# A change to a kernel

A Trainium2 kernel in raw Bass. Each change is traced through the code before it is run; then its result is given, and at the end why.

## The inputs

From the reference program:

~~~python
D_MODEL = 1024
BATCH = 1
SEQ = 256
DEPTH = 2
GRID_W = 64
CTX_LEN = 256
HEAD_DIM = 64
ROPE_THETA = 10000.0
EPS = 1e-6
NEG = -1e30
N_MOD = 6
A_HEADS = 8
A_KV_HEADS = 2
A_BLOCK = 128
A_WINDOW = 128
B_HEADS = 8
NA_ROWS = 8
NA_COLS = 16
C_HEADS = 4
C_DK = 128
C_DV = 256
C_GATE_RANK = 16
C_GATE_TAU = 16.0
C_CHUNK = 64
PEER_HEADS = 8
PEER_NKEYS = 128
PEER_EXPERTS = PEER_NKEYS * PEER_NKEYS
PEER_QDIM = 256
PEER_HALF = PEER_QDIM // 2
PEER_TOPK = 16
PEER_BLOCK = 128
A_Q = A_HEADS * HEAD_DIM
A_KV = A_KV_HEADS * HEAD_DIM
B_W = B_HEADS * HEAD_DIM
C_K = C_HEADS * C_DK
C_V = C_HEADS * C_DV
KV_SPLITS = (A_KV, A_KV, B_W, B_W, C_K, C_V, 2 * C_GATE_RANK)
Q_SPLITS = (A_Q, B_W, C_K, C_V, 3 * D_MODEL)
N_KV_COLS = sum(KV_SPLITS)
IN_WIDTH = N_KV_COLS + sum(Q_SPLITS)
kernel_name = 'hybrid_dit_parallel_mixers_peer'
_drawn_inputs = setup_inputs
def setup_inputs(seed: int = 0) -> dict:
    key = jax.random.key(seed)
    ks = iter(jax.random.split(key, 40))
    def nrm(shape, scale):
        return jax.random.normal(next(ks), shape, jnp.float32) * scale
    D, Ly = D_MODEL, DEPTH
    return {
        'x': nrm((BATCH, SEQ, D), 1.0),
        'c': nrm((BATCH, D), 1.0),
        'ctx': nrm((BATCH, CTX_LEN, D), 1.0),
        'c_ctx': nrm((D,), 1.0),
        'w_mod': nrm((Ly, D, N_MOD * D), 0.5 * D ** -0.5),
        'b_mod': nrm((Ly, N_MOD * D), 0.02),
        'norm1': 1.0 + nrm((Ly, D), 0.05),
        'norm2': 1.0 + nrm((Ly, D), 0.05),
        'w_in': nrm((Ly, D, IN_WIDTH), D ** -0.5),
        'qn_a': 1.0 + nrm((Ly, HEAD_DIM), 0.05),
        'kn_a': 1.0 + nrm((Ly, HEAD_DIM), 0.05),
        'sink_a': nrm((Ly, A_HEADS), 0.5),
        'qn_b': 1.0 + nrm((Ly, HEAD_DIM), 0.05),
        'kn_b': 1.0 + nrm((Ly, HEAD_DIM), 0.05),
        'rpb_b': nrm((Ly, B_HEADS, 2 * NA_ROWS - 1, 2 * NA_COLS - 1), 0.1),
        'wa2_f': nrm((Ly, C_GATE_RANK, C_K), C_GATE_RANK ** -0.5),
        'ba_f': nrm((Ly, C_K), 0.1),
        'wa2_b': nrm((Ly, C_GATE_RANK, C_K), C_GATE_RANK ** -0.5),
        'ba_b': nrm((Ly, C_K), 0.1),
        'gn_c': 1.0 + nrm((Ly, C_DV), 0.05),
        'w_oa': nrm((Ly, A_Q, D), A_Q ** -0.5),
        'w_ob': nrm((Ly, B_W, D), B_W ** -0.5),
        'w_oc': nrm((Ly, C_V, D), C_V ** -0.5),
        'w_out': nrm((Ly, D, D), D ** -0.5),
        'w_pq': nrm((Ly, D, PEER_HEADS * PEER_QDIM), D ** -0.5),
        'pq_g': 1.0 + nrm((Ly, PEER_HALF), 0.05),
        'sub_keys': nrm((Ly, PEER_HEADS, 2, PEER_NKEYS, PEER_HALF), PEER_HALF ** -0.5),
        'peer_u': nrm((Ly, PEER_EXPERTS, D), D ** -0.5),
        'peer_v': nrm((Ly, PEER_EXPERTS, D), 0.5),
    }
def setup_inputs(seed=0):
    import zlib
    import numpy as np
    out = dict(_drawn_inputs(seed))
    spreads = {}
    factors = {'qn_a': 8.0,
     'kn_a': 8.0,
     'sink_a': 8.0,
     'qn_b': 8.0,
     'kn_b': 8.0,
     'rpb_b': 25.275,
     'ba_f': 5.478,
     'ba_b': 5.874,
     'gn_c': 4.322}
    for name, (base, spread) in spreads.items():
        noise = np.random.default_rng([zlib.crc32(name.encode()), seed]).standard_normal(out[name].shape)
        drawn = base * np.exp(spread * noise) if base else spread * noise
        out[name] = jnp.asarray(drawn.astype(out[name].dtype))
    for name, factor in factors.items():
        out[name] = (out[name] * factor).astype(out[name].dtype)
    return out
~~~

## The kernel

This version passes the check below. Parts that the changes do not touch are left out, as marked.

~~~python
from contextlib import ExitStack
import numpy as np
import concourse.bass as bass
from concourse import mybir
FP = mybir.dt.float32
I32 = mybir.dt.int32
U32 = mybir.dt.uint32
ALU = mybir.AluOpType
ACT = mybir.ActivationFunctionType
AX = mybir.AxisListType
P = 128
D = 1024
# ... lines 13 to 15 left out
NT = (SEQ + CTX) // P
LT = SEQ // P
GRID_W, NA_COLS = 64, 16
HD = 64
NEG = -1e30
EPS = 1e-6
CDK, CDV, CH = 128, 256, 4
TAU = 16.0
E_KEYS, E_HEADS, TOPK = 128, 8, 16
NEXP = E_KEYS * E_KEYS
PK = E_HEADS * TOPK
RING = 3
SLOT = 4096
# ... lines 29 to 35 stand in the diff
O_KC, O_VC, O_AC = 1280, 1792, 2816
O_QA, O_QB, O_QC, O_RC, O_G = 2848, 3360, 3872, 4384, 5408
KINDS = ["mod", "norm1", "attnA", "attnB", "gla0", "gla1", "merge", "norm2", "pick", "expert"]
# ... lines 39 to 44 stand in the diff
    units = []
    def add(run, name, cols, groups, engine):
        units.append(dict(run=run, name=name, layer=RUNS[run][1], cols=cols, groups=groups, engine=engine))
    for r, (kind, l) in enumerate(RUNS):
        nq = q_tiles(l)
        if kind == "attnA":
            add(r, "w_in", (O_KA, 256), NT, "act")
            add(r, "w_in", (O_QA, 512), nq, "act")
        elif kind == "attnB":
            add(r, "w_in", (O_KB, 512), NT, "act")
            add(r, "w_in", (O_QB, 512), nq, "act")
            add(r, "w_in", (O_VB, 512), NT, "act")
        elif kind in ("gla0", "gla1"):
            hp = int(kind[-1])
            add(r, "w_in", (O_AC, 32), 2, "act")
            add(r, "w_in", (O_KC + 256 * hp, 256), 2, "act")
            add(r, "w_in", (O_QC + 256 * hp, 256), 2, "act")
            add(r, "w_in", (O_VC + 512 * hp, 512), NT, "act")
            add(r, "w_in", (O_RC + 512 * hp, 512), nq, "act")
        elif kind == "merge":
            for br, name in enumerate(("w_oa", "w_ob", "w_oc")):
                for quarter in range(4):
                    add(r, name, (256 * quarter, 256), 4, "mix")
                    units[-1]["gate_col"] = O_G + D * br + 256 * quarter
            for half in range(2):
                add(r, "w_out", (512 * half, 512), nq, "dve")
        elif kind == "pick":
            add(r, "sub_keys", (0, 0), 4, "dve")
            for n in range(4):
                add(r, "w_pq", (512 * n, 512), 4, "act")
# ... lines 75 to 81 left out
def count_groups():
# ... lines 83 to 90 left out
    for n, u in enumerate(UNITS):
        u["free_after"] = u["first"] + u["groups"]
# ... lines 93 to 96 left out
RUN_UNITS = [[n for n, u in enumerate(UNITS) if u["run"] == r and u["name"] != "w_mod"] for r in range(len(RUNS))]
RUN_MODS = [[n for n, u in enumerate(UNITS) if u["run"] == r and u["name"] == "w_mod"] for r in range(len(RUNS))]
# ... lines 99 to 101 left out
def signals(r):
    kind, l = RUNS[r]
    nq = q_tiles(l)
    na = len(ATT_UNITS[l])
    if kind == "mod":
        return dict(mod_small=1 if l == 0 else 0, mod_cols=1, mod_sig=1, mod_act_in=1)
    if kind in ("norm1", "norm2"):
        n = NT if kind == "norm1" else nq
        back = 2 * n if kind == "norm2" else 0
        return dict(norm_sq=1, norm_var=1, norm_std=1, norm_x=n, norm_T=2 * n + back, norm_h=2 * n, norm_tok=back)
    if kind in ("attnA", "attnB"):
        nbias = 4 * LT if kind == "attnB" else 0
        return dict(bias_turned=nbias, bias_ready=nbias, prep_var=NT, prep_std=NT, prep_qk=NT, qk_T=NT + nq, qk_copied=NT + nq,
                    scores=na, score_max=na, probs=na, probs_T=na, probs_copied=na, heads_out=nq,
                    heads_normed=nq, heads_T=nq, heads_copied=nq)
    if kind in ("gla0", "gla1"):
        return dict(gla_z=4, gla_soft=4, gla_zfree=4, gla_ready=1,
                    gla_diff=2 + LEVELS, gla_exp=4 + LEVELS, gla_fac=4 + LEVELS, gla_sg=nq,
                    gla_kT=6, gla_kcopied=6, gla_upd=6, gla_state=6,
                    gla_att=LEVELS + 1, gla_attfree=LEVELS + 1,
                    gla_o=nq, gla_osq=nq, gla_ovar=nq, gla_ostd=nq, gla_oy=nq, gla_oT=nq, gla_ocopied=nq)
# ... lines 123 to 134 stand in the diff
    bases, now = [], {}
    for r in range(len(RUNS)):
        bases.append(dict(now))
        for name, n in signals(r).items():
            now[name] = now.get(name, 0) + n
    return bases, now
BASES, TOTALS = signal_bases()
def backbone(nc, t, out):
    ctx = ExitStack()
    with ctx:
        def sb(name, shape, dt=FP):
            return ctx.enter_context(nc.sbuf_tensor(name, shape, dt))
        x_sb = sb("x_sb", [P, NT, D])
        hT = sb("hT", [P, KC, NT * P])
# ... lines 149 to 154 left out
        iota = sb("iota", [P, TOPK])
# ... lines 156 to 177 left out
        bank = [ctx.enter_context(nc.psum_tensor(f"bank{i}", [P, 512], FP)) for i in range(8)]
# ... lines 179 to 183 left out
        row_in = [ctx.enter_context(nc.semaphore(f"row_in{i}")) for i in range(GB)]
        S = sems
# ... lines 186 to 270 left out
        def arena_merge():
            a = carve()
            return dict(y=a(KC * NT * P).rearrange("p (k t) -> p k t", k=KC),
# ... lines 274 to 277 left out
        def junk_and_diag(z):
            return dict(junk=z.rearrange("p (b d) -> p b d", b=2),
                        diag=z[:, 0:DB * P].rearrange("p (b t) -> p b t", b=DB))
        def arena_peer():
            a = carve()
            tok, idx, gval, rstd = a(NT * D), a(NT * PK), a(NT * PK), a(64)
            rows = a(GB * D)
            return dict(tok=tok.rearrange("p (t d) -> p t d", t=NT),
                        idx=idx.bitcast(I32).rearrange("p (t k) -> p t k", t=NT),
                        gval=gval.rearrange("p (t k) -> p t k", t=NT), rstd=rstd,
                        rows=rows.rearrange("p (b d) -> p b d", b=GB),
# ... lines 289 to 294 stand in the diff
                        stage=a(16).bitcast(I32),
                        s=oT[:, :, :].rearrange("p c (g n) -> p (c g) n", n=P)
                        .rearrange("p (t g) n -> p t g n", t=NT),
                        hot=hT[:, 0:4, :].rearrange("p c (m j) -> p (c m) j", j=TOPK),
                        cand=hT[:, 4:8, :].rearrange("p c (h m) -> p (c h) m", h=2),
                        tv=a(PK), tp=a(PK).bitcast(U32), gs=a(8),
                        ie=a(2 * PK).rearrange("p (w k) -> p w k", w=2),
                        sv=a(256).rearrange("p (g k) -> p g k", g=16),
                        si=a(256).bitcast(U32).rearrange("p (g k) -> p g k", g=16),
                        k12=a(256).bitcast(U32).rearrange("p (w k) -> p w k", w=2),
                        k12f=a(256).rearrange("p (w k) -> p w k", w=2))
        block = ctx.enter_context(nc.Block())
        def arena_in_count(r):
            return sum({"attnA": 1, "attnB": 17, "gla0": 5, "gla1": 5}.get(kind, 0) for kind, _ in RUNS[:r + 1])
# ... lines 309 to 312 left out
        def _(sp):
            for name, dst in (("ident", ident[:, :]), ("turn", turn[:, :]), ("iota", iota[:, :]),
# ... lines 315 to 338 left out
        def _(pool):
            arena_loads = [0]
            for r, (kind, l) in enumerate(RUNS):
# ... lines 342 to 347 left out
                elif kind == "attnA":
                    pool.dma_start(arena_attn(0)["mask"], t["mask_a"]).then_inc(S["arena_in"], 16)
                elif kind == "attnB":
                    a = arena_attn(1)
                    pool.dma_start(a["mask"], t["mask_b"]).then_inc(S["arena_in"], 16)
                    for qr in range(SEQ // GRID_W):
                        for kr in range(SEQ // GRID_W):
                            src = bass.AP(t["rpb_b"].tensor, l * 8 * 465 + (7 + kr - qr) * 31 + NA_COLS - GRID_W,
# ... lines 356 to 359 left out
                elif kind in ("gla0", "gla1"):
# ... lines 361 to 365 left out
                    for d, name in enumerate(("wa2_f", "wa2_b")):
                        pool.dma_start(g["w2"][:, d, :], t[name][l][:, 256 * hp:256 * (hp + 1)])\
                            .then_inc(S["arena_in"], 16)
                elif kind == "expert":
                    e = arena_peer()
                    nq = q_tiles(l)
# ... lines 372 to 395 stand in the diff
            def open_group(n, j):
                if j == 0:
                    pe.wait_ge(ring_in[n % RING], UNITS[n]["loaded"])
                g = UNITS[n]["first"] + j
                if g >= 4:
# ... lines 401 to 403 left out
            def tokens_major(n, w, tiles):
                sv = slot_view(n)
                for i in range(tiles):
                    b = open_group(n, i)
                    for k in range(KC):
                        m = nc.tensor.matmul(b[:, 0:w], hT[:, k, P * i:P * (i + 1)], sv[:, k, 0:w],
# ... lines 410 to 417 left out
            def mod_turn(n):
                pe.wait_ge(S["evac_act"], GROUPS[UNITS[n]["first"]][1])
# ... lines 420 to 431 left out
            def features_major(n, j, c0, w, src, tokens):
                sv = slot_view(n)
# ... lines 434 to 438 left out
            for r, (kind, l) in enumerate(RUNS):
# ... lines 440 to 479 left out
                elif kind in ("attnA", "attnB"):
# ... lines 481 to 511 left out
                    def scores(u):
                        i, h = ATT_UNITS[l][u]
                        half, qc = (h // 4, h % 4) if br == 0 else (h % 2, h // 2)
                        kch = 0 if br == 0 else qc
                        lo = 0 if i < LT else SEQ
                        rows = slice(HD * half, HD * (half + 1))
# ... lines 518 to 562 left out
                elif kind in ("gla0", "gla1"):
# ... lines 564 to 569 left out
                    for d in range(2):
                        pe.wait_ge(S["evac_act"], GROUPS[UNITS[ua]["first"] + 1][1])
# ... lines 572 to 594 left out
                    for n, (d, s) in enumerate(steps):
# ... lines 596 to 599 left out
                        if n == 0:
                            pe.wait_ge(S["evac_act"], GROUPS[UNITS[uv]["first"] + NT - 1][1])
# ... lines 602 to 651 left out
                elif kind == "merge":
# ... lines 653 to 667 left out
                    pe.wait_ge(S["evac_dve"], GROUPS[UNITS[n_last]["first"] + 3][1])
                    for n in u:
                        sv = slot_view(n)
# ... lines 671 to 676 left out
                elif kind == "pick":
                    a = arena_peer()
                    us, upq = units[0], units[1:]
                    sv = slot_view(us)
# ... lines 681 to 686 left out
                    def score(gr):
                        n, j = upq[gr // 4], gr % 4
                        pe.wait_ge(S["evac_act"], GROUPS[UNITS[n]["first"] + j][1])
                        if gr == 0:
                            pe.wait_ge(S["evac_dve"], GROUPS[UNITS[us]["first"] + 3][1])
                            pe.wait_ge(S["gate_copied"], at("gate_copied", 4))
                        if gr >= 3:
                            pe.wait_ge(S["pk_scopied"], at("pk_scopied", gr - 2))
# ... lines 695 to 701 left out
                        last.then_inc(S["pk_score"], 1)
# ... lines 703 to 708 left out
                elif kind == "expert":
                    e = arena_peer()
                    if l == 0:
                        pe.sem_inc(S["ex_sums"], DB)
                    used0 = BASES[r].get("ex_used", 0)
                    for i in range(nq):
# ... lines 715 to 717 left out
                        with pe.Fori(0, PK // 16) as it:
                            for n in range(16):
                                s = n % GB
                                pe.wait_ge(row_in[s], it * 32 + 16 * (used0 // GB + (2 * i + 1) * (PK // GB) + n // GB + 1))
                                pe.wait_ge(S["ex_diag"], it * 16 + at("ex_diag", i * PK + n + 1))
# ... lines 723 to 732 left out
        def _(act):
            chain = [0]
            def link(ins):
                chain[0] += 1
                ins.then_inc(S["act_chain"], 1)
                act.wait_ge(S["act_chain"], chain[0])
            def wait_group(n, j):
                act.wait_ge(S["group_done"], UNITS[n]["first"] + j + 1)
# ... lines 741 to 768 left out
            for r, (kind, l) in enumerate(RUNS):
# ... lines 770 to 782 left out
                elif kind in ("norm1", "norm2"):
# ... lines 784 to 792 left out
                    nc.scalar.activation(small[:, 8:8 + n], small[:, 4:4 + n], ACT.Sqrt).then_inc(S["norm_std"], 1)
# ... lines 794 to 798 left out
                elif kind in ("attnA", "attnB"):
# ... lines 800 to 815 left out
                    for i in range(NT):
                        act.wait_ge(S["prep_var"], at("prep_var", i + 1))
                        nh = (kw + (512 if i < nq else 0)) // HD
                        nc.scalar.activation(a["ss"][:, i, 0:nh], a["ss"][:, i, 0:nh], ACT.Sqrt).then_inc(S["prep_std"], 1)
# ... lines 820 to 859 left out
                elif kind in ("gla0", "gla1"):
# ... lines 861 to 932 left out
                    for i in range(nq):
                        act.wait_ge(S["gla_ovar"], at("gla_ovar", i + 1))
                        nc.scalar.activation(g["ss"][:, 8 + 2 * i:10 + 2 * i], g["ss"][:, 8 + 2 * i:10 + 2 * i],
                                             ACT.Sqrt).then_inc(S["gla_ostd"], 1)
# ... lines 937 to 944 left out
                elif kind == "merge":
# ... lines 946 to 948 left out
                    for q, n in enumerate(u):
# ... lines 950 to 952 left out
                        for c in range(2):
                            b = wait_group(n, 2 * c)
                            if m >= 2:
                                act.wait_ge(S["evac_dve"], GROUPS[UNITS[u[(m - 2) // 2]]["first"] + 2 * ((m - 2) % 2) + 1][1])
# ... lines 957 to 959 left out
                elif kind == "pick":
                    a = arena_peer()
                    if l + 1 < DEPTH:
                        small_loads(l + 1)
                    gate_diag(a["gdiag"], 5)
                    for gr in range(16):
                        b = wait_group(units[1 + gr // 4], gr % 4)
                        if gr >= 2:
# ... lines 968 to 981 stand in the diff
                        with act.Fori(0, PK // 16) as it:
                            for n in range(16):
                                act.wait_ge(S["ex_sums"], it * 16 + at("ex_sums", i * PK + n + 1))
                                act.sem_inc(S["diags_granted"], 1)
# ... lines 986 to 995 stand in the diff
            for z, val, _ in rows:
                last = v.max(val[:, 0:8], z)
            link(last)
            for z, val, place in rows:
                v.max_index(place[:, 0:8], val[:, 0:8], z)
            for z, val, _ in rows:
                last = v.match_replace(z, val[:, 0:8], z, -3.0e38)
            link(last)
            for z, val, _ in rows:
                last = v.max(val[:, 8:16], z)
            link(last)
            for z, val, place in rows:
                last = v.max_index(place[:, 8:16], val[:, 8:16], z)
            link(last)
        @block.vector
        def _(dve):
            chain = [0]
            v = nc.vector
            def link(ins):
                chain[0] += 1
                ins.then_inc(S["dve_chain"], 1)
                dve.wait_ge(S["dve_chain"], chain[0])
            def signal(ins, name, at, n):
                ins.then_inc(S[name], 1)
                dve.wait_ge(S[name], at(name, n))
            def wait_group(n, j):
                dve.wait_ge(S["group_done"], UNITS[n]["first"] + j + 1)
                return group_bank(n, j)
            def evac_count(n, j):
                return GROUPS[UNITS[n]["first"] + j][1]
            def mod_finish(k0, k1):
                last = v.tensor_tensor(mod_col[:, k0:k1, :, :].rearrange("p i k s -> p (i k) s"),
                                       mod_raw[:, KC * k0:KC * k1, :],
                                       par_col[:, 48 + KC * k0:48 + KC * k1].unsqueeze(2)
                                       .broadcast_to([P, KC * (k1 - k0), 2]), ALU.add)
                link(last)
                w = 0 if k0 == 0 else 1
# ... lines 1033 to 1077 stand in the diff
                nq_tok = nq * P
                units = RUN_UNITS[r]
                meet_before(dve, r)
                if kind == "mod":
                    m = arena_mod()
                    dve.wait_ge(S["mod_sig"], at("mod_sig", 1))
                    v.tensor_copy(par_col[:, :], bank[4][:, 0:96])
                    v.tensor_tensor(c_col[:, :, :], bank[4][:, 32:48].rearrange("p (s k) -> p s k", s=2),
                                    m["sig"].rearrange("p (s k) -> p s k", s=2), ALU.mult)\
# ... lines 1087 to 1092 left out
                elif kind in ("norm1", "norm2"):
# ... lines 1094 to 1097 left out
                    v.tensor_scalar(small[:, 4:4 + n], small[:, 0:n], 1.0 / D, EPS, ALU.mult, ALU.add)\
                        .then_inc(S["norm_var"], 1)
                    dve.wait_ge(S["norm_std"], at("norm_std", 1))
                    link(v.reciprocal(small[:, 12:12 + n], small[:, 8:8 + n]))
                    def normalise(i):
                        if i >= 2:
                            dve.wait_ge(S["norm_T"], at("norm_T", 2 * i - 2))
                        v.tensor_scalar(a["xn"][:, i % 2, :], x_sb[:, i, :], small[:, 12 + i:13 + i], None, ALU.mult)\
# ... lines 1106 to 1121 left out
                elif kind in ("attnA", "attnB"):
# ... lines 1123 to 1125 left out
                    for i in range(NT):
                        w = kw + (512 if i < nq else 0)
                        nh = w // HD
# ... lines 1129 to 1145 left out
                    for i in range(NT):
                        w = kw + (512 if i < nq else 0)
                        nh = w // HD
# ... lines 1149 to 1204 left out
                elif kind in ("gla0", "gla1"):
# ... lines 1206 to 1222 left out
                        last = v.tensor_tensor_scan(g["P"][d], g["reset"], g["P"][d], 0.0, ALU.mult, ALU.add)
# ... lines 1224 to 1259 left out
                            last = v.tensor_copy(g["S"][d][:, 0, :, :], b[:, :].rearrange("p (h v) -> p h v", h=2))
# ... lines 1261 to 1263 left out
                                last = v.scalar_tensor_tensor(out=g["S"][d][:, s, hh, :], in0=g["S"][d][:, s - 1, hh, :],
                                                              scalar=g["dec"][:, d, i, hh:hh + 1],
                                                              in1=b[:, CDV * hh:CDV * (hh + 1)],
                                                              op0=ALU.mult, op1=ALU.add)
# ... lines 1268 to 1293 left out
                    for i in range(nq):
                        dve.wait_ge(S["gla_osq"], at("gla_osq", i + 1))
                        v.tensor_scalar(g["ss"][:, 8 + 2 * i:10 + 2 * i], g["ss"][:, 2 * i:2 * i + 2], 1.0 / CDV, EPS,
                                        ALU.mult, ALU.add).then_inc(S["gla_ovar"], 1)
                    for i in range(nq):
# ... lines 1299 to 1311 left out
                        v.tensor_tensor(y, y, g["sg"][:, i % 2, :], ALU.mult).then_inc(S["gla_oy"], 1)
                elif kind == "merge":
# ... lines 1314 to 1317 left out
                    for q, n in enumerate(gates):
                        for c in range(2):
# ... lines 1320 to 1323 left out
                            if q < 4:
                                v.tensor_tensor(y, b[:, 0:nq_tok], sg, ALU.mult).then_inc(S["evac_dve"], 1)
                            else:
                                link(v.tensor_tensor(tmp, b[:, 0:nq_tok], sg, ALU.mult))
                                v.tensor_tensor(y, y, tmp, ALU.add).then_inc(S["evac_dve"], 1)
# ... lines 1329 to 1334 left out
                    for half, n in enumerate(units[-2:]):
                        cols = slice(512 * half, 512 * (half + 1))
                        for i in range(nq):
                            b = wait_group(n, i)
                            tmp = a["tmp"][:, i % 2, :]
                            link(v.tensor_tensor(tmp, b[:, :], a["gb"][:, 0 if i < LT else 1, cols], ALU.mult))
                            v.tensor_tensor(x_sb[:, i, cols], x_sb[:, i, cols], tmp, ALU.add).then_inc(S["evac_dve"], 1)
                elif kind == "pick":
                    a = arena_peer()
                    for j in range(4):
                        b = wait_group(units[0], j)
                        v.tensor_scalar(a["skT"][:, 4 * j:4 * j + 4, :], b[:, :].rearrange("p (g n) -> p g n", g=4),
                                        par_col[:, 24:25], None, ALU.mult).then_inc(S["evac_dve"], 1)
                    for s in range(4):
                        dve.wait_ge(S["gate_b"], at("gate_b", s + 1))
                        v.tensor_copy(a["gb"][:, s // 2, 512 * (s % 2):512 * (s % 2) + 512], bank[4 + s][:, :])\
                            .then_inc(S["gate_copied"], 1)
                    for gr in range(16):
                        dve.wait_ge(S["pk_score"], at("pk_score", gr + 1))
# ... lines 1354 to 1369 stand in the diff
                        for n in range(GB):
                            v.memset(e["acc"][:, P * n:P * (n + 1)], 0.0).then_inc(S["ex_used"], 1)
                    used0 = BASES[r].get("ex_used", 0)
                    rows0 = used0 // GB
                    for i in range(nq):
                        for table in range(2):
# ... lines 1376 to 1383 stand in the diff
                                                     ALU.mult))
# ... lines 1385 to 1391 stand in the diff
                                        dve.wait_ge(S["ex_used"], it * 16 + (used0 + GB + ps * PK + n))
                                        if table == 0:
                                            dve.wait_ge(row_in[s], it * 32 + 16 * (rows0 + ps * (PK // GB) + n // GB + 1))
                                            v.scalar_tensor_tensor(
                                                out=e["junk"][:, n % 2, :], in0=e["rows"][:, s, :], scalar=1.0,
                                                in1=e["tok"][:, i, :], op0=ALU.mult, op1=ALU.mult,
                                                accum_out=e["dots"][:, bass.ds(it * 16 + n, 1)]).then_inc(S["ex_used"], 1)
                                        else:
                                            dve.wait_ge(S["ex_sums"], it * 16 + at("ex_sums", DB + i * PK + n + 1))
                                            v.scalar_tensor_tensor(
# ... lines 1402 to 1409 stand in the diff
                        v.tensor_tensor(e["acc"][:, 0:HALF], bank[i % 2][:, :], gate[:, 0:HALF], ALU.mult)
                        link(v.tensor_tensor(e["acc"][:, HALF:D], e["acc"][:, HALF:D], gate[:, HALF:D], ALU.mult))
                        link(v.tensor_tensor(x_sb[:, i, :], x_sb[:, i, :], e["acc"], ALU.add))
                dve.drain().then_inc(S["phase_end"], 1)
def shape_constants():
# ... lines 1415 to 1418 left out
    ang = np.concatenate([row * inv, row * inv, col * inv, col * inv], axis=-1).astype(np.float32)
# ... lines 1420 to 1435 left out
    return dict(ident=np.eye(P, dtype=np.float32), turn=turn, cos=tiles(np.cos(ang)), sin=tiles(np.sin(ang) * sign),
                mask_a=tiles(mask_a), mask_b=tiles(mask_b), lvl=lvl, diag2=2.0 * np.eye(P, dtype=np.float32),
                reset=reset.reshape(P, -1),
                iota=np.tile(np.arange(TOPK, dtype=np.float32), (P, 1)))
# ... lines 1440 to 1454 left out
~~~

## The check

Each version is built for the chip and then run in the instruction-level simulator with its race detector on. The run must end, and the outputs must be finite and agree with the reference within bounds. A version can fail by a data race, a semaphore race, a deadlock, NaN or inf, wrong values, a read of memory that it has not written, or a refusal by the build. The simulator fills memory that was never written with NaN and refuses most reads of bytes that still belong to an earlier tile.

## Change 1, to the kernel above

~~~diff
--- before.py
+++ after.py
@@ -29,7 +29,6 @@
 LEVELS = 7
 GB = 8
 DB = 4
-STRETCHES = [((0, 2), (2, 4), (4, 6), (6, 8)), ((0, 1), (1, 2), (2, 3), (3, 5), (5, 6), (6, 8))]
 HALF = D // 2
 PADW = P + 1
 O_KA, O_VA, O_KB, O_VB = 0, 128, 256, 768
@@ -39,6 +38,15 @@
 RUNS = [(kind, l) for l in range(DEPTH) for kind in KINDS]
 MOD_AT = {("mod", 0): (0, range(0, 4)), ("gla0", 0): (0, range(4, 12)), ("gla1", 0): (1, range(0, 4)),
           ("gla0", 1): (1, range(4, 12))}
+def stretches(i, table, nq):
+    ahead = (i + 1, 0, 0) if i + 1 < nq else None
+    if table == 0:
+        if i == 0:
+            return [(k, k + 1, (0, 1, k)) for k in range(4)] + [(4, 8, ahead)]
+        return [(0, 8, ahead)]
+    if ahead is None:
+        return [(0, 8, None)]
+    return [(k - 1, k, (i + 1, k // 4, k % 4)) for k in range(1, 8)] + [(7, 8, None)]
 def q_tiles(l):
     return NT if l < DEPTH - 1 else LT
 def weight_units():
@@ -123,12 +131,12 @@
     if kind == "merge":
         return dict(mod_rest=1, gate_diag=1, gate_b=4, gate_copied=4)
     if kind == "pick":
-        return dict(pk_score=16, pk_scopied=16, pk_var=1, pk_std=1, pk_top=1, pk_exp=1, pk_idx=1,
+        return dict(pk_score=16, pk_scopied=16, pk_var=2, pk_std=2, pk_top=1, pk_idx=1,
                     gate_diag=1, gate_b=4, gate_copied=4)
     if kind == "expert":
         return dict(ex_gelu=nq, ex_stage=nq * 2 * PK // GB,
                     ex_used=nq * 2 * PK,
-                    pk_top=nq - 1, pk_exp=nq - 1, pk_idx=nq - 1,
+                    pk_top=2 * nq - 1, pk_exp=nq, pk_idx=2 * nq - 1,
                     ex_coef=nq, ex_diag=nq * PK, ex_sums=nq * PK, ex_total=nq)
     return {}
 def signal_bases():
@@ -289,6 +297,8 @@
                         skT=rows[:, 0:2048].rearrange("p (g n) -> p g n", g=16),
                         qT=rows[:, 2048:3072].rearrange("p (b k) -> p b k", b=2),
                         q2T=rows[:, 3072:4096].rearrange("p (b k) -> p b k", b=2),
+                        hot_first=rows[:, 6144:7168].rearrange("p (m j) -> p m j", j=TOPK),
+                        cand_first=rows[:, 7168:8192].rearrange("p (h m) -> p h m", h=E_HEADS // 2),
                         gdiag=rows[:, 4096:6144].rearrange("p (s d) -> p s d", s=2),
                         **junk_and_diag(a(2 * D)), acc=a(D),
                         dots=a(PK), gel=a(PK), coef=a(PK), gb=a(2 * D).rearrange("p (s d) -> p s d", s=2),
@@ -372,24 +382,25 @@
                     tables = [t[name].rearrange("l e d -> (l e) d") for name in ("peer_u", "peer_v")]
                     passes = [(i, table) for i in range(nq) for table in tables]
                     for ps, (i, table) in enumerate(passes):
-                        if ps % 2 == 0 and i >= 1:
-                            pool.wait_ge(S["pk_idx"], at("pk_idx", i))
-                        with pool.Fori(0, PK // 16) as it:
-                            for half in range(2):
-                                first = BASES[r].get("ex_used", 0) + ps * PK + 8 * half
-                                stage_n = BASES[r].get("ex_stage", 0) + ps * 16 + half + 1
-                                pool.tensor_copy(e["stage"][:, 8 * half:8 * half + 8],
-                                                 e["idx"][:, i, bass.ds(it * 16 + 8 * half, 8)])\
-                                    .then_inc(S["ex_stage"], 1)
-                                pool.wait_ge(S["ex_stage"], it * 2 + stage_n)
-                                for s in range(GB):
-                                    pool.wait_ge(S["ex_used"], it * 16 + (first + 1 + s))
-                                    pool.sem_inc(S["slots_granted"], 1)
-                                    pool.indirect_dma_start(
-                                        out=e["rows"][:, s, :], out_offset=None, in_=table,
-                                        in_offset=bass.IndirectOffsetOnAxis(
-                                            ap=e["stage"][:, 8 * half + s:8 * half + s + 1], axis=0),
-                                    ).then_inc(row_in[s], 16)
+                        for hh in range(2):
+                            if ps % 2 == 0 and (i, hh) != (0, 0):
+                                pool.wait_ge(S["pk_idx"], at("pk_idx", 2 * i + hh))
+                            with pool.Fori(4 * hh, 4 * hh + 4) as it:
+                                for half in range(2):
+                                    first = BASES[r].get("ex_used", 0) + ps * PK + 8 * half
+                                    stage_n = BASES[r].get("ex_stage", 0) + ps * 16 + half + 1
+                                    pool.tensor_copy(e["stage"][:, 8 * half:8 * half + 8],
+                                                     e["idx"][:, i, bass.ds(it * 16 + 8 * half, 8)])\
+                                        .then_inc(S["ex_stage"], 1)
+                                    pool.wait_ge(S["ex_stage"], it * 2 + stage_n)
+                                    for s in range(GB):
+                                        pool.wait_ge(S["ex_used"], it * 16 + (first + 1 + s))
+                                        pool.sem_inc(S["slots_granted"], 1)
+                                        pool.indirect_dma_start(
+                                            out=e["rows"][:, s, :], out_offset=None, in_=table,
+                                            in_offset=bass.IndirectOffsetOnAxis(
+                                                ap=e["stage"][:, 8 * half + s:8 * half + s + 1], axis=0),
+                                        ).then_inc(row_in[s], 16)
                 pool.drain().then_inc(S["phase_end"], 1)
         @block.tensor
         def _(pe):
@@ -968,14 +979,16 @@
                             act.wait_ge(S["pk_score"], at("pk_score", gr - 1))
                         nc.scalar.activation(a["q2T"][:, gr % 2, 0:nq * P], b[:, 0:nq * P], ACT.Square)
                         nc.scalar.copy(a["qT"][:, gr % 2, 0:nq * P], b[:, 0:nq * P]).then_inc(S["evac_act"], 1)
-                    act.wait_ge(S["pk_var"], at("pk_var", 1))
-                    rstd = a["rstd"].rearrange("p (g t) -> p g t", t=NT)[:, :, 0:nq]
-                    nc.scalar.activation(rstd, rstd, ACT.Sqrt).then_inc(S["pk_std"], 1)
-                    act.wait_ge(S["pk_top"], at("pk_top", 1))
-                    nc.scalar.activation(a["gval"][:, 0, :], a["gval"][:, 0, :], ACT.Exp).then_inc(S["pk_exp"], 1)
+                        if gr in (9, 15):
+                            half = gr // 15
+                            act.wait_ge(S["pk_var"], at("pk_var", half + 1))
+                            rstd = a["rstd"].rearrange("p (g t) -> p g t", t=NT)[:, 8 * half:8 * half + 8, 0:nq]
+                            nc.scalar.activation(rstd, rstd, ACT.Sqrt).then_inc(S["pk_std"], 1)
                 elif kind == "expert":
                     e = arena_peer()
                     for i in range(nq):
+                        act.wait_ge(S["pk_top"], at("pk_top", 2 * i + 1))
+                        nc.scalar.activation(e["gval"][:, i, :], e["gval"][:, i, :], ACT.Exp).then_inc(S["pk_exp"], 1)
                         act.wait_ge(S["ex_used"], at("ex_used", GB + (2 * i + 1) * PK))
                         nc.scalar.activation(e["gel"], e["dots"], ACT.Gelu).then_inc(S["ex_gelu"], 1)
                         act.wait_ge(S["ex_coef"], at("ex_coef", i + 1))
@@ -986,10 +999,6 @@
                                 nc.scalar.activation(e["diag"][:, n % DB, :], ident[:, :], ACT.Identity,
                                                      scale=e["coef"][:, bass.ds(it * 16 + n, 1)])\
                                     .then_inc(S["ex_diag"], 1)
-                        if i + 1 < nq:
-                            act.wait_ge(S["pk_top"], at("pk_top", i + 1))
-                            nc.scalar.activation(e["gval"][:, i + 1, :], e["gval"][:, i + 1, :], ACT.Exp)\
-                                .then_inc(S["pk_exp"], 1)
                 act.drain().then_inc(S["phase_end"], 1)
         def top16(rows, link):
             v = nc.vector
@@ -1033,45 +1042,60 @@
                 return v.scalar_tensor_tensor(out=scale_col[:, w, :, :], in0=mod_col[:, 3 * w + 1, :, :], scalar=1.0,
                                               in1=par_col[:, 8 * w:8 * w + 8].unsqueeze(2).broadcast_to([P, KC, 2]),
                                               op0=ALU.add, op1=ALU.mult)
-            def choose(i, part, l, at, n):
+            def choose(i, half, step, l, at, n):
                 a = arena_peer()
-                s, sv, si, tv, tp = a["s"][:, i, :, :], a["sv"], a["si"], a["tv"], a["tp"]
+                nh = E_HEADS // 2
+                heads, groups = slice(nh * half, nh * half + nh), slice(2 * nh * half, 2 * nh * half + 2 * nh)
+                picks = slice(TOPK * nh * half, TOPK * nh * (half + 1))
+                s, sv, si = a["s"][:, i, :, :], a["sv"][:, groups, :], a["si"][:, groups, :]
+                tv, tp = a["tv"], a["tp"]
+                if (i, half) == (0, 0):
+                    cand, hot = a["cand_first"], a["hot_first"]
+                else:
+                    cand, hot = a["cand"][:, heads, :], a["hot"][:, picks, :]
                 lists = sv.rearrange("p (h w) k -> p h w k", w=2)
-                tv3 = tv.rearrange("p (h k) -> p h k", h=E_HEADS)
-                g3 = a["gval"][:, i, :].rearrange("p (h k) -> p h k", h=E_HEADS)
-                if part < 3:
-                    top16([(s[:, gr, :], sv[:, gr, :], si[:, gr, :]) for gr in range(6 * part, min(6 * part + 6, 16))],
-                          link)
-                if part == 2:
+                if step == 0:
+                    top16([(s[:, gr, :], a["sv"][:, gr, :], a["si"][:, gr, :])
+                           for gr in range(groups.start, groups.stop)], link)
+                elif step == 1:
                     rstd = a["rstd"].rearrange("p (g t) -> p g t", t=NT)
-                    link(v.tensor_tensor(sv, sv, rstd[:, :, i:i + 1].broadcast_to([P, 16, TOPK]), ALU.mult))
-                    c4 = a["cand"].rearrange("p h (j k) -> p h j k", k=TOPK)
-                    link(v.tensor_tensor(c4, lists[:, :, 0, :].unsqueeze(3).broadcast_to([P, E_HEADS, TOPK, TOPK]),
-                                         lists[:, :, 1, :].unsqueeze(2).broadcast_to([P, E_HEADS, TOPK, TOPK]),
+                    link(v.tensor_tensor(sv, sv, rstd[:, groups, i:i + 1].broadcast_to([P, 2 * nh, TOPK]), ALU.mult))
+                    c4 = cand.rearrange("p h (j k) -> p h j k", k=TOPK)
+                    link(v.tensor_tensor(c4, lists[:, :, 0, :].unsqueeze(3).broadcast_to([P, nh, TOPK, TOPK]),
+                                         lists[:, :, 1, :].unsqueeze(2).broadcast_to([P, nh, TOPK, TOPK]),
                                          ALU.add))
-                elif part in (3, 4):
-                    top16([(a["cand"][:, h, :], tv[:, TOPK * h:TOPK * (h + 1)], tp[:, TOPK * h:TOPK * (h + 1)])
-                           for h in range(4 * (part - 3), 4 * (part - 2))], link)
-                elif part == 5:
-                    v.tensor_tensor(g3, tv3, tv3[:, :, 0:1].broadcast_to([P, E_HEADS, TOPK]), ALU.subtract)\
+                    top16([(cand[:, h - heads.start, :], tv[:, TOPK * h:TOPK * (h + 1)], tp[:, TOPK * h:TOPK * (h + 1)])
+                           for h in range(heads.start, heads.stop)], link)
+                elif step == 2:
+                    tv3 = tv[:, picks].rearrange("p (h k) -> p h k", h=nh)
+                    g3 = a["gval"][:, i, picks].rearrange("p (h k) -> p h k", h=nh)
+                    v.tensor_tensor(g3, tv3, tv3[:, :, 0:1].broadcast_to([P, nh, TOPK]), ALU.subtract)\
                         .then_inc(S["pk_top"], 1)
-                    v.tensor_scalar(a["k12"][:, 0, :], tp, 4, None, ALU.logical_shift_right)
-                    v.tensor_scalar(a["k12"][:, 1, :], tp, TOPK - 1, None, ALU.bitwise_and)
+                    v.tensor_scalar(a["k12"][:, 0, picks], tp[:, picks], 4, None, ALU.logical_shift_right)
+                    v.tensor_scalar(a["k12"][:, 1, picks], tp[:, picks], TOPK - 1, None, ALU.bitwise_and)
                     link(v.tensor_copy(sv, si))
-                    link(v.tensor_copy(a["k12f"], a["k12"]))
-                elif part in (6, 7):
-                    w = part - 6
-                    link(v.tensor_tensor(a["hot"], a["k12f"][:, w, :].unsqueeze(2).broadcast_to([P, PK, TOPK]),
-                                         iota[:, :].unsqueeze(1).broadcast_to([P, PK, TOPK]), ALU.is_equal))
-                    h4 = a["hot"].rearrange("p (h k) j -> p h k j", h=E_HEADS)
+                    link(v.tensor_copy(a["k12f"][:, :, picks], a["k12"][:, :, picks]))
+                if step >= 2:
+                    w = step - 2
+                    link(v.tensor_tensor(hot, a["k12f"][:, w, picks].unsqueeze(2).broadcast_to([P, nh * TOPK, TOPK]),
+                                         iota[:, :].unsqueeze(1).broadcast_to([P, nh * TOPK, TOPK]), ALU.is_equal))
+                    h4 = hot.rearrange("p (h k) j -> p h k j", h=nh)
                     link(v.tensor_tensor(h4, h4, lists[:, :, w, :].unsqueeze(2)
-                                         .broadcast_to([P, E_HEADS, TOPK, TOPK]), ALU.mult))
-                    link(v.tensor_reduce(a["ie"][:, w, :], a["hot"], AX.X, ALU.add))
-                if part == 7:
-                    link(v.scalar_tensor_tensor(out=a["ie"][:, 0, :], in0=a["ie"][:, 0, :], scalar=float(E_KEYS),
-                                                in1=a["ie"][:, 1, :], op0=ALU.mult, op1=ALU.add))
-                    signal(v.tensor_scalar(a["idx"][:, i, :], a["ie"][:, 0, :], float(l * NEXP), None, ALU.add),
+                                         .broadcast_to([P, nh, TOPK, TOPK]), ALU.mult))
+                    link(v.tensor_reduce(a["ie"][:, w, picks], hot, AX.X, ALU.add))
+                if step == 3:
+                    link(v.scalar_tensor_tensor(out=a["ie"][:, 0, picks], in0=a["ie"][:, 0, picks],
+                                                scalar=float(E_KEYS), in1=a["ie"][:, 1, picks],
+                                                op0=ALU.mult, op1=ALU.add))
+                    signal(v.tensor_scalar(a["idx"][:, i, picks], a["ie"][:, 0, picks], float(l * NEXP), None, ALU.add),
                            "pk_idx", at, n)
+            def query_norms(half, nq, at):
+                a = arena_peer()
+                rstd = a["rstd"].rearrange("p (g t) -> p g t", t=NT)[:, 8 * half:8 * half + 8, 0:nq]
+                v.tensor_scalar(rstd, bank[7][:, 8 * nq * half:8 * nq * (half + 1)].rearrange("p (g t) -> p g t", t=nq),
+                                1.0 / P, EPS, ALU.mult, ALU.add).then_inc(S["pk_var"], 1)
+                dve.wait_ge(S["pk_std"], at("pk_std", half + 1))
+                link(v.reciprocal(rstd, rstd))
             for r, (kind, l) in enumerate(RUNS):
                 at = At(r)
                 nq = q_tiles(l)
@@ -1354,16 +1378,13 @@
                         signal(v.tensor_copy(a["s"][:, 0:nq, gr, :],
                                              bank[4 + gr % 3][:, 0:nq_tok].rearrange("p (t n) -> p t n", t=nq)),
                                "pk_scopied", at, gr + 1)
-                        if gr in (5, 11):
-                            choose(0, gr // 6, l, at, 1)
-                    v.tensor_scalar(a["rstd"].rearrange("p (g t) -> p g t", t=NT)[:, :, 0:nq],
-                                    bank[7][:, 0:16 * nq].rearrange("p (g t) -> p g t", t=nq), 1.0 / P, EPS,
-                                    ALU.mult, ALU.add).then_inc(S["pk_var"], 1)
-                    dve.wait_ge(S["pk_std"], at("pk_std", 1))
-                    rstd = a["rstd"].rearrange("p (g t) -> p g t", t=NT)[:, :, 0:nq]
-                    link(v.reciprocal(rstd, rstd))
-                    for part in range(2, 8):
-                        choose(0, part, l, at, 1)
+                        if gr == 7:
+                            choose(0, 0, 0, l, at, 1)
+                        elif gr == 9:
+                            query_norms(0, nq, at)
+                        elif gr in (10, 11, 12):
+                            choose(0, 0, gr - 9, l, at, 1)
+                    query_norms(1, nq, at)
                 elif kind == "expert":
                     e = arena_peer()
                     if l == 0:
@@ -1376,8 +1397,7 @@
                             ps = 2 * i + table
                             if table == 1:
                                 g3 = e["gval"][:, i, :].rearrange("p (h k) -> p h k", h=E_HEADS)
-                                if i >= 1:
-                                    dve.wait_ge(S["pk_exp"], at("pk_exp", i))
+                                dve.wait_ge(S["pk_exp"], at("pk_exp", i + 1))
                                 link(v.tensor_reduce(e["gs"], g3, AX.X, ALU.add))
                                 link(v.reciprocal(e["gs"], e["gs"]))
                                 link(v.tensor_tensor(g3, g3, e["gs"].unsqueeze(2).broadcast_to([P, E_HEADS, TOPK]),
@@ -1385,7 +1405,7 @@
                                 dve.wait_ge(S["ex_gelu"], at("ex_gelu", i + 1))
                                 v.tensor_tensor(e["coef"], e["gel"], e["gval"][:, i, :], ALU.mult)
                                 signal(v.memset(e["acc"], 0.0), "ex_coef", at, i + 1)
-                            for part, (it0, it1) in enumerate(STRETCHES[table]):
+                            for it0, it1, choice in stretches(i, table, nq):
                                 with dve.Fori(it0, it1) as it:
                                     for n in range(16):
                                         s = n % GB
@@ -1402,8 +1422,9 @@
                                                 out=e["acc"][:, HALF:D], in0=e["rows"][:, s, HALF:D],
                                                 scalar=e["coef"][:, bass.ds(it * 16 + n, 1)],
                                                 in1=e["acc"][:, HALF:D], op0=ALU.mult, op1=ALU.add).then_inc(S["ex_used"], 1)
-                                if it1 < PK // 16 and i + 1 < nq:
-                                    choose(i + 1, 3 * table + part, l, at, i + 1)
+                                if choice is not None:
+                                    tile, half, step = choice
+                                    choose(tile, half, step, l, at, 2 * tile + half)
                         dve.wait_ge(S["ex_used"], used0 + GB + (2 * i + 2) * PK)
                         dve.wait_ge(S["ex_total"], at("ex_total", i + 1))
                         gate = e["gb"][:, 0 if i < LT else 1, :]
~~~

### Trace

1. The diff, hunk by hunk.
 - Constants: `STRETCHES` goes; `stretches(i, table, nq)` yields (it0, it1, choice).
 - `signals`: pick gets pk_var=2, pk_std=2, pk_top=1, pk_idx=1, no pk_exp; expert gets pk_top=2nq-1, pk_exp=nq, pk_idx=2nq-1.
 - `arena_peer`: `hot_first` is rows[6144:7168], `cand_first` is rows[7168:8192].
 - Pool: each pass splits into two Fori, 0..4 and 4..8, with pk_idx waits on even passes.
 - Act pick: Sqrt after gr 9 and gr 15, per half; the Exp moves to the head of expert, waiting pk_top 2i+1.
 - Act expert: the trailing Exp is removed.
 - Vector: `choose` by half and step; `query_norms`; pick calls one or the other at gr 7, 9, 10, 11, 12, and `query_norms(1, nq, at)` after the loop; expert waits pk_exp i+1; choices run after stretches.

2. Order of choices, nq=4. Pick: choose(0,0,0..3), n=1, one pk_idx. Expert i=0, table 0: stretches (0,1),(1,2),(2,3),(3,4) carry (0,1,0..3), with n=2·0+1=1; then (4,8,(1,0,0)). Table 1, i=0: k=1..7 gives (1, k//4, k%4): (1,0,1),(1,0,2),(1,0,3),(1,1,0)..(1,1,3), then (7,8). All eight steps of tile 1 run. Table 0, i=1: (0,8,(2,0,0)). At i=3 ahead is None. Steps are complete.

3. Counts. pk_idx in expert: one for (0,1) and two for each of tiles 1..nq-1, so 1+2(nq-1)=2nq-1. That matches. `signal` waits at(name, n) on its own increment; in pick n=1 against the pick base. In expert, (0,1) has n=1, (1,0) n=2, (1,1) n=3, against a base that already contains pick's 1. Matches.

4. pk_top: signalled at step 2 for each (tile, half): pick 1, expert 2nq-1. Act waits at("pk_top", 2i+1), base after pick: i=0 needs one expert signal, which is (0,1); i=1 needs 3, which is (1,1). So gval[:, i, :] holds both halves before the Exp. Exp count nq. Matches, and Vector waits pk_exp i+1.

5. Does the Exp placement deadlock? Act at i=0 waits pk_top 1, given by Vector in table 0 after stretch (2,3), which needs ex_used and row_in for its 0..2, i.e. the first 48 rows. Pool hands out its 0..3 in hh=0 with no pk_idx wait. Vector then runs stretch (3,4), choose(0,1,3) signals pk_idx; Pool's hh=1 waits pk_idx 2·0+1=1. Stretch (4,8) follows. No cycle. For i=1, (i,hh)=(1,0) waits pk_idx 2, (1,1) waits 3; both are signalled during table 1 of i=0, by k=3 and k=7. Pool must first serve all of pass 1, where ps%2==1 has no wait, and only then pass 2. During table 1 of tile 0, Act is in its diagonal loop; its next Exp follows the loop. Table 1 needs ex_sums and diag from PE and Act, which do not wait on the choices. Closed.

6. Act's semaphore table: the waits `ex_used` at GB+(2i+1)PK come after the Exp; table 0 has ended by then. Vector's table-1 preamble waits pk_exp then ex_gelu; Act supplies both in that order.

7. Pool loop indices: `pool.Fori(4*hh, 4*hh+4)`. Targets use it*16 plus first, with `it` 4..7 in the second loop: it=4, half=0: first+64+1+s, the same as one 0..8 loop. ex_stage: it*2+stage_n, per pass 16. Total nq·2·16 equals nq*2*PK//GB=nq·32. Matches. `slots_granted` is incremented per DMA as before. `stage` is overwritten eight columns at a time while earlier indirect DMAs may still read their offsets: half 0 of the next trip overwrites columns 0:8 whose DMAs were waited by half 1's `ex_used` first+1+s, since consumption of row s implies that DMA completed. Half 1's last grant of slot 7 covers the previous eight. Unchanged by the split.

8. Buffers of the first choice. gdiag is rows 4096:6144, skT 0:2048, qT/q2T 2048:4096; GB*D=8192. hot_first 1024 = 64×16, cand_first 1024 = 4×256. Disjoint, and exact at 8192. hT is still read by the w_pq matmuls in pick, which explains the separate buffers. Who else touches rows 6144:8192 during pick? Slots 6 and 7 are gathered only in expert; do Pool's gathers start before Vector's pick ends? The run boundary `meet_before(dve, r)` and `phase_end` appear for the engines; Vector's drain is at the end of each run (indentation of the drain is inside the run loop). Pool's part of meet_before is in left-out lines; the old kernel also needed it for skT and qT in the same rows. Closed as far as printed.

9. hT use by (0,1): step 1 uses cand[:, 4:8] = hT chunks 4:8, step 2 hot[:, 64:128]. These run in expert, after all w_pq matmuls. hot = hT[0:4], 4·512/16=128 rows; cand 4·512=2048 = 8×256. Slices fit. Chunk grouping `"p c (h m)"` with h=2 gives 8 heads of 256. Fine. `hot` is P×64×16; h4 with h=4 gives k=16. Fine.

10. s for tile 0 half 0: groups 0:8, needed at gr 7. pk_scopied 8 is signalled with Vector's own wait before choose. Step 0's top16 overwrites s in place (match_replace) for tile 0 groups 0..7 only. Group (h w) ordering gives heads 0..3. s lives in oT; no one else reads it. oT as `p (c g) n` → 4×16 groups, fitted before.

11. query_norms(0) runs after gr 9's copy, reading bank[7][:, 0:8·nq]. Are groups 0..7's norm sums finished? PE's q2T sums go to bank 7 in `score`, left out in part (695-701). The wait printed is pk_score 10 on Vector, and `last.then_inc(S["pk_score"], 1)` ends each score; the column layout g-major, `0:16*nq` with (g t), gives group g's columns at g·nq. So by pk_score 10, columns 0..39 are written. Question: does PE write bank 7 for score 10 or 11 while Vector reads it? score(gr) at gr>=3 waits pk_scopied gr-2: score(10) waits for 8, score(11) for 9, score(12) for 10. Before query_norms(0), Vector has signalled pk_scopied 10. So scores 10, 11 and 12 are free to run during Vector's read, unless an Act wait holds them.

12. Act as a possible holder. score(gr) waits evac_act of group gr. Act handles gr=9, increments evac_act, then waits pk_var 1 before gr=10's evacuation. Hence evac_act for group 10 cannot land before `pk_var` 1, which the bank-7 read itself increments on completion. So score(10) cannot start until Vector's read of bank 7 has finished. PE's earlier scores 0..9 are complete by pk_score 10. That closes the collision: gr 9 is exactly the chosen place. The in-group order on Act: copy.then_inc precedes the `if gr in (9, 15)` block, so score(9) gets its input and Vector reaches pk_score 10. No cycle: score(9) waits pk_scopied 7.

13. Could a projection matmul use bank 7? group_bank's lines are left out; open_group's g>=4 suggests four rotating banks, scores use 4..6. Closed by the old full read of bank 7.

14. has_written: does a half read of bank 7 disturb sums? Vector reads change no bits, as the Trainium skill's PSUM page states, and each score's bank-7 writes land in their own columns.

15. Half 1: Act after gr 15 waits pk_var 2; Vector's query_norms(1) follows gr 15; reads columns 8nq:16nq after pk_score 16, when no score remains. pk_std at half+1 matches. rstd slices [8:16] disjoint from the half read by choose(0,0,1). reciprocal in place is linked.

16. Act's Sqrt at gr 9 writes rstd after pk_var 1, and Vector waits pk_std 1. rstd is 64 = 16×4; at nq=2 the slice 0:2. Fine.

17. Inside choose: step 1 links `cand` before top16; step 2's tensor_tensor reads tv, linked inside top16. The two k12 shifts precede link(tensor_copy(sv, si)); k12f reads k12 after that link. A link on a later Vector instruction covers earlier ones in the FIFO queue. g3 is not read on Vector until after pk_exp. sv=si writes only this half's groups, while step 1's tv read of sv is done. Steps 2 and 3 read lists (sv as indices) and k12f. `if step >= 2` runs after the elif for step 2. Good.

18. Do steps interleave across halves? (1,0,0) writes sv groups 0:8 after tile 0's (0,1,3) finished; tile 0's half 0 indices are already in idx. With (1,0,0) in table 0 and (1,0,1) in table 1, sv[0:8] is untouched between. tv/k12 picks are per half. gval[:, 1, ...] differs from the gval[:, 0] that table 1 reads. idx tile i halves: Pool reads columns it*16..; hh=0 covers 0:64, matching picks 0:64. Vector writes columns 64:128 of tile 0 while Pool reads 0:64, disjoint bytes.

19. nq=2 for l=1: i=0: table 0 ahead (1,0,0); table 1 all of tile 1; i=1: (0,8,None), (0,8,None). pk counts 3, 3, 2. Matches. s is filled for tiles 0..1.

20. Table-1 stretch order: (0,1),(1,2)…(6,7),(7,8) covers 0..8 once; `row_in` and `ex_used` targets are functions of it alone. DB=4 diags and PE's Fori are unaffected. Does Vector's long choose stall PE? PE's loop waits for rows and diags, and Pool refills the rows only after Vector's `ex_used`, so it can delay PE; it makes no cycle, since choose waits only on Vector's own increments. The dve_chain counter is a Python count and choose calls lie outside Fori.

21. gval's removed pick Exp: pick no longer needs Act to read pk_top; no waiter for the old pk_exp remains in printed lines. The riskiest access is Vector's mid-pick read of bank 7, closed by Act's `act.wait_ge(S["pk_var"], ...)` before group 10's evacuation. Slice ops such as max on 256 columns are as legal as before. The forecast is that the run ends with agreeing outputs.

Verdict before the run: it passes the check (chance of passing: 85 in 100).

### Result

The version passed the check.

## Why change 1 passed

A near version failed with a data race:

~~~text
RaceCondition: Single-core race (core 0)
WRITE(hT) without proper synchronization with prior op READ(hT) which is PE instruction #2066, but this WRITE is only synchronized with PE instructions through #2061.
Prior Instruction I-6527 :  PE Matmult out=[dt.float32@bank0_set:[[512, 128], [1, 512]]] in=[dt.float32@hT_set+2048:[[4096, 128], [1, 512]], dt.float32@ring_set+6144:[[12288, 128], [1, 128]]] start_tensor_calc=False stop_tensor_calc=False tile_size=(128, 128) tile_position=(0, 0) 
[cut]
~~~

From that version to this one:

~~~diff
--- before.py
+++ after.py
@@ -298,4 +298,6 @@
                         qT=rows[:, 2048:3072].rearrange("p (b k) -> p b k", b=2),
                         q2T=rows[:, 3072:4096].rearrange("p (b k) -> p b k", b=2),
+                        hot_first=rows[:, 6144:7168].rearrange("p (m j) -> p m j", j=TOPK),
+                        cand_first=rows[:, 7168:8192].rearrange("p (h m) -> p h m", h=E_HEADS // 2),
                         gdiag=rows[:, 4096:6144].rearrange("p (s d) -> p s d", s=2),
                         **junk_and_diag(a(2 * D)), acc=a(D),
@@ -1048,4 +1050,8 @@
                 s, sv, si = a["s"][:, i, :, :], a["sv"][:, groups, :], a["si"][:, groups, :]
                 tv, tp = a["tv"], a["tp"]
+                if (i, half) == (0, 0):
+                    cand, hot = a["cand_first"], a["hot_first"]
+                else:
+                    cand, hot = a["cand"][:, heads, :], a["hot"][:, picks, :]
                 lists = sv.rearrange("p (h w) k -> p h w k", w=2)
                 if step == 0:
@@ -1055,9 +1061,9 @@
                     rstd = a["rstd"].rearrange("p (g t) -> p g t", t=NT)
                     link(v.tensor_tensor(sv, sv, rstd[:, groups, i:i + 1].broadcast_to([P, 2 * nh, TOPK]), ALU.mult))
-                    c4 = a["cand"][:, heads, :].rearrange("p h (j k) -> p h j k", k=TOPK)
+                    c4 = cand.rearrange("p h (j k) -> p h j k", k=TOPK)
                     link(v.tensor_tensor(c4, lists[:, :, 0, :].unsqueeze(3).broadcast_to([P, nh, TOPK, TOPK]),
                                          lists[:, :, 1, :].unsqueeze(2).broadcast_to([P, nh, TOPK, TOPK]),
                                          ALU.add))
-                    top16([(a["cand"][:, h, :], tv[:, TOPK * h:TOPK * (h + 1)], tp[:, TOPK * h:TOPK * (h + 1)])
+                    top16([(cand[:, h - heads.start, :], tv[:, TOPK * h:TOPK * (h + 1)], tp[:, TOPK * h:TOPK * (h + 1)])
                            for h in range(heads.start, heads.stop)], link)
                 elif step == 2:
@@ -1072,5 +1078,4 @@
                 if step >= 2:
                     w = step - 2
-                    hot = a["hot"][:, picks, :]
                     link(v.tensor_tensor(hot, a["k12f"][:, w, picks].unsqueeze(2).broadcast_to([P, nh * TOPK, TOPK]),
                                          iota[:, :].unsqueeze(1).broadcast_to([P, nh * TOPK, TOPK]), ALU.is_equal))
~~~

The easiest place to break was the first half choice, whose steps 1 to 3 now run inside pick at `elif gr in (10, 11, 12):`. At that point the tensor engine may still be running w_pq projections that read hT. `a["cand"]` and `a["hot"]` are views of hT.

The line that keeps it right is `cand, hot = a["cand_first"], a["hot_first"]` for `(i, half) == (0, 0)`. It puts that scratch in rows 6144:8192, clear of skT, qT, q2T and gdiag. All other choices run in expert and keep the hT views.

The near version lacks that branch. Its message reports a WRITE(hT) synchronised with PE only through #2061, against the read by #2066. That matmul reads hT at +2048, which is chunk 4 and the start of `cand`. The writer is not named; it is likely the `c4` write at gr 10. The deciding rule comes from the message: a write must be ordered after the earlier read. Vector's `pk_score` wait covers finished scores, not projections issued after them.

The other new exposure, reading bank 7 in mid-pick, holds because Act waits `pk_var` before it evacuates group 10, and score(10) needs that evacuation.

The trace in hindsight. The forecast was right. Step 8 decided it: "hT is still read by the w_pq matmuls in pick, which explains the separate buffers", and the near version's run confirms it. Steps 11 and 12 rightly close the bank 7 read; the 40 columns for ten groups at nq=4 recount.

Step 17 is false in "step 1's tv read of sv": step 1 reads sv in the `rstd` multiply and the `c4` add, and tv is filled from `cand`; the order it claims still holds through `link`. Of its "two k12 shifts" the second is a `bitwise_and`.

Step 9 is false in "cand[:, 4:8] = hT chunks 4:8": `cand` starts at chunk 4 with two heads to a chunk, so heads 4:8 are hT chunks 6:8. Its conclusion stands, since these writes come after pick. Step 19's "table 1 all of tile 1" is only the seven steps left after (1,0,0), which runs in table 0.

Step 8 rested on the left-out `meet_before`, step 13 on the left-out `group_bank`, and steps 11 and 14 on left-out score lines. The pass settles these doubts for the simulator only; a chip run is not run.

To carry over. When work is moved earlier to overlap a phase, check each scratch view it writes against operands that phase's other engines still read, and ask whether the wait covers those reads or only later results.
